# A change to a kernel

A Trainium2 kernel in Tile. Each change is traced through the code before it is run; then its result is given, and at the end why.

## The inputs

From the reference program:

~~~python
D_MODEL = 1024
BATCH = 1
SEQ = 512
DEPTH = 1
HEAD_DIM = 64
FOX_HEADS = 4
RWKV_HEADS = 8
MOBA_HEADS = 4
FOX_W = FOX_HEADS * HEAD_DIM
RWKV_W = RWKV_HEADS * HEAD_DIM
MOBA_W = MOBA_HEADS * HEAD_DIM
D_MIX = FOX_W + RWKV_W + MOBA_W
DECAY_LORA = 64
AAA_LORA = 64
GATE_LORA = 128
MOBA_BLOCK = 256
MOBA_TOPK = 3
FOX_Q_BLOCK = 128
MOBA_Q_BLOCK = 64
D_FF = 2816
CONV_W = 3
NORM_EPS = 1e-6
GN_EPS = 64e-5
FOX_COLS = 3 * FOX_W + FOX_HEADS
RWKV_COLS = 3 * RWKV_W + DECAY_LORA + AAA_LORA + GATE_LORA
MOBA_COLS = 3 * MOBA_W
D_IN = FOX_COLS + RWKV_COLS + MOBA_COLS
RWKV_SPLITS = [RWKV_W, 2 * RWKV_W, 3 * RWKV_W, 3 * RWKV_W + DECAY_LORA, 3 * RWKV_W + DECAY_LORA + AAA_LORA]
kernel_name = "hymba_style_fox_rwkv7_moba_hybrid"
_first_inputs = setup_inputs
~~~

The reference program's inputs, by name, type and shape:

~~~text
x: float32 [1, 512, 1024]
c: float32 [1, 1024]
w_mod: float32 [1, 1024, 6144]
b_mod: float32 [1, 6144]
norm_mix: float32 [1, 1024]
w_in: float32 [1, 1024, 3332]
fox_f_bias: float32 [1, 4]
rwkv_mu: float32 [1, 1792]
rwkv_w0: float32 [1, 512]
rwkv_w2: float32 [1, 64, 512]
rwkv_a0: float32 [1, 512]
rwkv_a2: float32 [1, 64, 512]
rwkv_g2: float32 [1, 128, 512]
rwkv_k_k: float32 [1, 512]
rwkv_k_a: float32 [1, 512]
rwkv_r_k: float32 [1, 8, 64]
rwkv_ln_w: float32 [1, 512]
rwkv_ln_b: float32 [1, 512]
w_out: float32 [1, 1024, 1024]
norm_ffn: float32 [1, 1024]
w_up: float32 [1, 1024, 5632]
conv_w: float32 [1, 3, 5632]
conv_b: float32 [1, 5632]
w_down: float32 [1, 2816, 1024]
norm_final: float32 [1024]
~~~

## The kernel

This version passes the check below. Parts that the changes do not touch are left out, as marked.

~~~python
import itertools
import math
from contextlib import ExitStack
import concourse.bass as bass
import concourse.tile as tile
from concourse import mybir
from concourse._compat import with_exitstack
from concourse.masks import make_identity
F32 = mybir.dt.float32
F32R = mybir.dt.float32r
BF16 = mybir.dt.bfloat16
AF = mybir.ActivationFunctionType
OP = mybir.AluOpType
AX = mybir.AxisListType
PSUM = bass.MemoryType.PSUM
P = 128
T = 512
D = 1024
NK = D // P
NT = T // P
HD = 64
C = 64
NC_ = T // C
D_FF = 2816
NF = D_FF // P
NORM_EPS = 1e-6
GN_EPS = 64e-5
KAPPA = math.exp(-0.5)
NEG = -1e30
WCOLS = 520
VECS = (("c", 8), ("b_mod", 48), ("norm_mix", 8), ("mu", 14), ("w0", 4), ("a0", 4), ("k_k", 4), ("k_a", 4), ("r_k", 4),
        ("ln_w", 4), ("ln_b", 4), ("norm_ffn", 8))
MENG = {mybir.EngineType.PE}
PRI = 600
PRI0 = 100
SIDE = 1
VT = "ch"
G1, G2, G3, A1, A2 = 3, 1, 1, 2, 0
KV = 4
RJ = 2
WM = 5
PB = 3
V3 = "pv"
FP = 2
SH = 0
UPW = 3
TM = 8
FG = 2
UP2 = 3
XP = 9
MG = [2, 2, 2, 2, 2, 2, 2, 2]
PAT = ['a1', 'a1', '1', '']
PENG = ['PE', 'Activation']
HV0 = 1
HV1 = 0
HV2 = 0
FR0 = 4
FR1 = 1
FR2 = 1
GLJ = 1
G4 = 4
F1 = 1
F2 = (2, 2, 2, 0)
LEAD = (3, 4)
KO = 1
MP = ['', '2', '2']
PT = 3
GE = 3
SQ = 3
WARM = 4
CL = 4
CR = 1
CF = 13
CM = 8
LW = 6
PRI2 = 200
FILLS = [1,2,2,2,0,2,2,2,2,3,3,1,2,2,1,1,3,0,1,2,3]
ENGINES = {mybir.EngineType.PE, mybir.EngineType.DVE, mybir.EngineType.Activation, mybir.EngineType.Pool,
           mybir.EngineType.SP}
class Feed:
    def __init__(self, stage, split, ahead):
        self.stage, self.split, self.ahead = stage, split, ahead
        self.chunks, self.staged, self.ready, self.pos, self.sub = [], 0, 0, 0, 0
        self.ws = {}
        self.side, self.count = [], 0
    def add(self, load, units, name, ready=None):
        self.chunks.append((load, units, name, ready))
    def step(self):
        with self.ahead():
            while self.ready < min(len(self.chunks), self.pos + 3):
                if self.staged == self.ready:
                    self.fetch()
                if self.ws[self.ready]:
                    self.ws[self.ready] = self.split(self.ws[self.ready])
                self.ready += 1
            while self.staged < min(len(self.chunks), self.ready + 3):
                self.fetch()
        units = self.chunks[self.pos][1]
        units[self.sub](self.ws[self.pos])
        self.count += 1
        if self.side and self.count % SIDE == 0:
            self.side.pop(0)()
        self.sub += 1
        if self.sub == len(units):
            del self.ws[self.pos]
            self.pos, self.sub = self.pos + 1, 0
    def fetch(self):
        load = self.chunks[self.staged][0]
        self.ws[self.staged] = load and self.stage(*load)
        self.staged += 1
    def run(self, n):
        while n > 0 and self.pos < len(self.chunks):
            ready = self.chunks[self.pos][3]
            if ready and not ready():
                return
            self.step()
            n -= 1
    def until(self, name):
        while any(c[2] == name for c in self.chunks[self.pos:]):
            self.step()
@with_exitstack
def hybrid_trunk(ctx, tc, x, vecs, convs, mod_cols, mod_gates, in_first, in_cols, in_fox, in_moba, fox_f_bias, lora,
                 rwkv_g2, w_out, w_up, w_down, norm_final, out):
    nc = tc.nc
    mm = nc.tensor.matmul
    V, S, G = nc.vector, nc.scalar, nc.gpsimd
    dma = nc.sync.dma_start
    H = [slice(0, 64), slice(64, 128)]
    def c3(ap):
        return ap.rearrange("p (c t) -> p c t", t=C)
    def f32(ap):
        return ap.bitcast(F32)
    consts = ctx.enter_context(tc.tile_pool(name="consts", bufs=1))
    hbuf = ctx.enter_context(tc.tile_pool(name="hbuf", bufs=1))
    wpool = ctx.enter_context(tc.tile_pool(name="wpool", bufs=3))
    rows = ctx.enter_context(ExitStack())
    rp = rows.enter_context(tc.tile_pool(name="rows", bufs=1))
    sp = rows.enter_context(tc.tile_pool(name="start", bufs=1))
    vrows = rp.tile([sum(n for _, n in VECS), P], F32, name="vrows")
    dma(vrows, vecs)
    xs = sp.tile([P, NT, D], F32, name="xs")
    for i in range(NT):
        dma(xs[:, i, :], x[0, i * P:(i + 1) * P, :])
    vrows2 = rp.tile([88, 2, P], F32, name="vrows2")
    row = {name: sum(n for _, n in VECS[:i]) for i, (name, _) in enumerate(VECS)}
    ident = consts.tile([P, P], F32, name="ident")
    make_identity(nc, ident)
    ones32 = consts.tile([P, 1], F32, name="ones32")
    V.memset(ones32, 1.0)
    ones = consts.tile([P, P], F32R, name="ones")
    V.tensor_copy(ones, ones32.to_broadcast([P, P]))
    eps = consts.tile([P, 2], F32, name="eps")
    V.memset(eps[:, 0:1], NORM_EPS)
    V.memset(eps[:, 1:2], GN_EPS)
    ind = consts.tile([P, 32], F32, name="ind")
# ... lines 156 to 158 left out
    rest = consts.tile([P, 1], F32, name="rest")
# ... lines 160 to 163 left out
    ind64 = consts.tile([P, 32], F32, name="ind64")
    V.tensor_scalar(ind64, ind, 1.0 / HD, None, op0=OP.mult)
    indR = consts.tile([P, P], F32R, name="indR")
    vec1 = consts.tile([P, sum(n for _, n in VECS)], F32, name="vec1")
    vec2 = consts.tile([P, 2, 88], F32, name="vec2")
    omu = consts.tile([P, 14], F32, name="omu")
    omka = consts.tile([P, 4], F32, name="omka")
    def col(name, i):
        return vec1[:, row[name] + i:row[name] + i + 1]
    ps = ctx.enter_context(tc.tile_pool(name="ps", bufs=1, space=PSUM))
    chain = [ExitStack()]
    chp = [chain[0].enter_context(tc.tile_pool(name="chp", bufs=1, space=PSUM))]
    def bank(tag, shape=(P, T)):
        pool = chp[0] if tag == "ch" else ps
        return pool.tile(list(shape), F32, name=tag, tag=tag, bufs={"mm": 2, "at": 2, "ch": 3, "pv": 1}[tag])
    wpools = [(wpool, 3)]
    turn, hv = [0], [0]
    def stage_w(src, nkt=1):
        st = wpool.tile([P, WCOLS], F32, name="w_st", bufs=3)
        n = src.shape[1]
        dma(st[:, :n], src)
        return st, nkt, n
    def split_w(staged, share=0):
        st, nkt, n = staged
        pool, bufs = wpools[0] if len(wpools) == 1 or turn[0] % sum(b for _, b in wpools) < 3 else wpools[1]
        turn[0] += 1
        hi = pool.tile([P, WCOLS], F32R, name="w_hi", bufs=bufs)
        lo = pool.tile([P, WCOLS], F32R, name="w_lo", bufs=bufs)
        (V.tensor_copy if hv[0] else S.copy)(hi[:, :n], st[:, :n])
        e = V if share and turn[0] % share == 0 else G
        e.tensor_tensor(lo[:, :n], st[:, :n], f32(hi[:, :n]), op=OP.subtract)
        return [z[:, :n].rearrange("p (k n) -> p k n", k=nkt) for z in (hi, lo)]
    def load_w(src, nkt=1, share=0):
        return split_w(stage_w(src, nkt), share)
    hT_hi = hbuf.tile([P, NK, T], F32R, name="h_hi")
    hT_lo = hbuf.tile([P, NK, T], F32R, name="h_lo")
    BKT = hbuf.tile([P, 4, 8, P], F32, name="BKT", tag="x1")
    cact = consts.tile([P, NK], F32, name="cact")
    ss = sp.tile([P, NT], F32, name="ss")
    rs = sp.tile([P, NT], F32, name="rs")
    junk = sp.tile([P, D], F32, name="junk")
    xn = sp.tile([P, NT, D], F32, name="xn")
    xT = sp.tile([P, NK, T], F32, name="xT")
    cB = consts.tile([P, D], F32, name="cB")
    acc = sp.tile([P, NK, 2], F32, name="acc")
    md = sp.tile([P, NK, 2], F32, name="md")
    wm, ws, wk = {}, {}, {}
    NFIRST = 7
    FW = NFIRST * P
    def x_cols(i):
        for g in range(2):
            pt = bank(("mm", "at", "ch", "ch")[2 * (i % 2) + g], [P, 4, P])
            for e in range(4):
                nc.tensor.transpose(pt[:, e, :], xn[:, i, (4 * g + e) * P:(4 * g + e + 1) * P], ident)
            (S.copy if i > 0 else V.tensor_copy)(xT[:, 4 * g:4 * g + 4, P * i:P * i + P], pt)
    def mod_load(k):
        if k < NK:
            wm[k] = sp.tile([P, 2, D], F32, name="wm", bufs=4)
            for z in range(2):
                dma(wm[k][:, z, :], mod_cols[0, k, :, z, :])
    def mod_acc(k):
        for z in range(2):
            w = wm[k][:, z, :]
            V.scalar_tensor_tensor(w, w, 1.0, cB, op0=OP.mult, op1=OP.mult, accum_out=acc[:, k, z:z + 1])
    def first_load(k):
        if k < NK:
            ws[k] = sp.tile([P, FW], F32, name="ws", bufs=3)
            dma(ws[k], in_first[k])
    def first_split(k):
        hi = sp.tile([P, FW], F32R, name="whi", bufs=3)
        lo = sp.tile([P, FW], F32R, name="wlo", bufs=3)
        S.copy(hi, ws[k])
        V.tensor_tensor(lo, ws[k], f32(hi), op=OP.subtract)
        wk[k] = hi, lo
    hs = {}
    def modulate(k):
        S.activation(md[:, k, 0:1], acc[:, k, 0:1], AF.Identity, scale=col("norm_mix", k), bias=col("b_mod", 8 + k))
        S.activation(md[:, k, 1:2], acc[:, k, 1:2], AF.Identity, bias=col("b_mod", k))
        hs[k] = sp.tile([P, T], F32, name="h", bufs=2)
        S.activation(hs[k], xT[:, k, :], AF.Identity, scale=md[:, k, 0:1], bias=md[:, k, 1:2])
        S.copy(hT_hi[:, k, :], hs[k])
    def modulate_lo(k):
        V.tensor_tensor(hT_lo[:, k, :], hs.pop(k), f32(hT_hi[:, k, :]), op=OP.subtract)
    pri = [PRI0]
    feed = Feed(stage_w, split_w, lambda: tc.high_priority(offset=pri[0]))
    with tc.manual_schedule(engines=ENGINES):
        mod_load(0)
        first_load(0)
        for k in range(1, 4):
            mod_load(k)
            if k < 3:
                first_load(k)
        dma(vrows2, convs)
        S.activation(cact, eps[:, 0:1].to_broadcast([P, NK]), AF.Silu)
        pv = bank("pv")
# ... lines 259 to 262 left out
        V.tensor_copy(vec1, pv[:, :n])
        V.tensor_scalar(omu, vec1[:, row["mu"]:row["mu"] + 14], -1.0, 1.0, op0=OP.mult, op1=OP.add)
        V.tensor_scalar(omka, vec1[:, row["k_a"]:row["k_a"] + 4], -1.0, 1.0, op0=OP.mult, op1=OP.add)
        b8 = slice(row["b_mod"] + 8, row["b_mod"] + 16)
        V.scalar_tensor_tensor(vec1[:, b8], vec1[:, b8], 1.0, vec1[:, row["norm_mix"]:row["norm_mix"] + 8],
                               op0=OP.add, op1=OP.mult)
        pc = [bank("at") for z in range(2)]
        for k in range(NK):
            mm(pc[k // 4][:, P * (k % 4):P * (k % 4) + P], cact[:, k:k + 1].to_broadcast([P, P]), ident,
               start=True, stop=True)
        V.tensor_copy(cB[:, 0:T], pc[0])
        for i in range(NT):
# ... lines 275 to 286 left out
        for i in range(WARM):
            mm(idle, ident, xs[:, 0, 0:T], start=True, stop=True)
        first = [bank(t) for t in ("mm", "mm", "at", "at", "ch", "ch", "ch")]
        for k in range(NK):
# ... lines 291 to 305 left out
            if k > 4:
                feed.ws[k - 5] = split_w(feed.ws[k - 5])
                feed.ready += 1
            if k == KV:
                pv2 = bank("pv", [P, 2, 88])
                for i in range(2):
                    nc.tensor.transpose(pv2[:, i, :], vrows2[:, i, :], ident[:88, :88])
            elif k == KV + 1:
                V.tensor_copy(vec2, pv2)
                pi = bank("pv", [P, T])
                nc.tensor.transpose(pi[0:32, 0:P], ind, ident)
            elif k == KV + 2:
                for j in range(4):
                    V.tensor_copy(indR[32 * j:32 * j + 32, :], pi[0:32, 0:P])
            hi, lo = wk[k]
            for w, h, last in ((hi, hT_hi, False), (lo, hT_hi, False), (hi, hT_lo, True)):
                for j in range(NFIRST):
                    mm(first[j], w[:, P * j:P * j + P], h[:, k, :], start=k == 0 and w is hi and not last,
                       stop=k == NK - 1 and last)
    rows.close()
    mix = ctx.enter_context(ExitStack())
    mc = mix.enter_context(tc.tile_pool(name="mc", bufs=1))
    identb = mc.tile([P, P], BF16, name="identb")
    V.tensor_copy(identb, ident)
    cmask = mc.tile([P, P], BF16, name="cmask")
    G.memset(cmask, 0.0)
    G.affine_select(out=cmask, in_=cmask, compare_op=OP.is_ge, fill=NEG, base=0, pattern=[[-1, P]],
                    channel_multiplier=1)
    sgl = mc.tile([P, T], F32, name="sgl")
    def gate_bias(i):
        i0 = P * (row["b_mod"] + i)
        return vecs.rearrange("r p -> (r p)")[None, i0:i0 + D].to_broadcast([P, D])
    g1b = consts.tile([P, D], F32, name="g1b")
    dma(g1b, gate_bias(16))
    mod2 = consts.tile([P, 2, NK], F32, name="mod2")
    acc2 = consts.tile([P, 2, NK, 2], F32, name="acc2")
    maccs = {}
    def gate_steps(g, half, new_tile, new_w):
        def step(k):
            wm = new_w()
            dma(wm, mod_gates[g, half, k])
            if k == 0:
                maccs[g, half] = new_tile()
            m = maccs[g, half]
            if k == 0:
                V.tensor_scalar(m, wm, cact[:, 0:1], None, op0=OP.mult)
            else:
                V.scalar_tensor_tensor(m, wm, cact[:, k:k + 1], m, op0=OP.mult, op1=OP.add)
        return [lambda k=k: step(k) for k in range(NK)]
    def gate_parts(g, half, new_tile):
        m = maccs[g, half]
        hi, lo = maccs[g, half] = [new_tile(F32R) for i in range(2)]
        V.tensor_copy(hi, m)
        V.tensor_tensor(lo, m, f32(hi), op=OP.subtract)
    def gate_end(g, half, pt, dst):
        for i in range(2):
            mm(pt, ones, maccs[g, half][i], start=i == 0, stop=i == 1)
        d = dst[:, T * half:T * half + T]
        V.tensor_add(d, d, pt)
    def mod2_steps(new_w):
        def step(k, z, half):
            cols = slice(T * half, T * half + T)
            wm = new_w()
            dma(wm, mod_cols[1, k, :, z, cols])
            V.scalar_tensor_tensor(wm, wm, 1.0, cB[:, cols], op0=OP.mult, op1=OP.mult,
                                   accum_out=acc2[:, z, k, half:half + 1])
        return [lambda k=k, z=z, half=half: step(k, z, half) for k in range(NK) for z in range(2) for half in range(2)]
    def mod2_end():
        V.tensor_tensor(mod2, acc2[:, :, :, 0], acc2[:, :, :, 1], op=OP.add)
        b0 = row["b_mod"]
        V.tensor_add(mod2[:, 1, :], mod2[:, 1, :], vec1[:, b0 + 24:b0 + 32])
        V.tensor_add(mod2[:, 0, :], mod2[:, 0, :], vec1[:, b0 + 32:b0 + 40])
        n0 = row["norm_ffn"]
        V.scalar_tensor_tensor(mod2[:, 0, :], mod2[:, 0, :], 1.0, vec1[:, n0:n0 + 8], op0=OP.add, op1=OP.mult)
    PE = mybir.EngineType.PE
    def add_proj(tile, evac, name=None, tag="mm", ready=None):
        out = []
        def unit(q, z):
            def run(w):
                if q == 0 and z == 0:
                    out.append(bank(tag))
                k = 4 * q + z
                hi, lo = w
                mm(out[0], hi[:, z, :], hT_hi[:, k, :], start=k == 0, stop=False)
                mm(out[0], hi[:, z, :], hT_lo[:, k, :], start=False, stop=False)
                mm(out[0], lo[:, z, :], hT_hi[:, k, :], start=False, stop=k == NK - 1)
                if k == NK - 1:
                    evac(out[0])
            return run
# ... lines 395 to 416 left out
    with mix:
        p1 = mix.enter_context(tc.tile_pool(name="p1", bufs=1))
        AG = p1.tile([P, 2, 4, 8, 128], F32, name="AG")
        KR = p1.tile([P, 4, 8, 2, 64], F32, name="KR")
        PC = p1.tile([P, 4, 8], F32, name="PC")
        AA = p1.tile([P, 4, 8, 32], F32, name="AA")
        bon = p1.tile([P, T], F32R, name="bon")
        vt = {}
        def mix_evac(pz, i, out):
            if len(out.shape) == 3:
                S.activation(out, c3(pz), AF.Copy, scale=omu[:, i:i + 1])
                for d, e in (((slice(0, 8), slice(1, C)), (slice(0, 8), slice(0, C - 1))),
                             ((slice(1, 8), slice(0, 1)), (slice(0, 7), slice(C - 1, C)))):
                    o = out[:, d[0], d[1]]
                    V.scalar_tensor_tensor(o, c3(pz)[:, e[0], e[1]], col("mu", i), o, op0=OP.mult, op1=OP.add)
            else:
                S.activation(out, pz, AF.Copy, scale=omu[:, i:i + 1])
                V.scalar_tensor_tensor(out[:, 1:], pz[:, 0:T - 1], col("mu", i), out[:, 1:], op0=OP.mult, op1=OP.add)
        def v_evac(j):
            def run(pz):
                vt[j] = p1.tile([P, T], F32, name="kv", bufs=4)
                mix_evac(pz, 8 + j, vt[j])
            return run
        def block(par, blk):
            return slice(64 * par + 32 * blk, 64 * par + 32 * blk + 32)
        def two_parts(out, hi, x):
            V.tensor_copy(hi, x)
            V.scalar_tensor_tensor(out, f32(hi), rest, x, op0=OP.mult, op1=OP.add)
        def spread(out, j, x):
            r32 = slice(32 * j, 32 * j + 32)
            mm(out, indR[r32, :], x[r32], start=True, stop=True)
        with tc.tile_pool(name="prep", bufs=1) as pp:
            w2a2 = pp.tile([P, T], F32, name="w2a2", tag="BK1")
            dma(w2a2, lora)
            w2a2r = pp.tile([P, 2, T], F32R, name="w2a2r", tag="BK0")
            V.tensor_copy(w2a2r[:, 0, :], w2a2)
            G.tensor_tensor(w2a2r[:, 1, :], w2a2, f32(w2a2r[:, 0, :]), op=OP.subtract)
            reset = pp.tile([P, T], F32, name="reset", tag="BKs")
            V.memset(reset, 1.0)
            V.memset(reset[:, 0::64], 0.0)
            mask = pp.tile([P, 2, 64], F32, name="mask")
# ... lines 458 to 462 left out
            def r_evac(j, pz):
                mix_evac(pz, j, KR[:, j, :, 1, :])
# ... lines 465 to 472 left out
            def k_evac(j):
                vt[j] = p1.tile([P, T], F32, name="kv", bufs=4)
                mix_evac(first[2 + j], 4 + j, vt[j])
            def k_square(j):
                sq[j] = pp.tile([P, T], F32, name="sq", bufs=SQ)
                S.activation(sq[j], vt[j], AF.Square, scale=col("k_k", j))
                mm(pss[32 * j:32 * j + 32, :], ind, sq[j], start=True, stop=True)
                if j < 3:
                    feed.run(FR2)
            wa = pp.tile([P, T], F32, name="wa", tag="P3")
            nrm = pp.tile([P, T], F32, name="nrm1", tag="BK2")
            nrm_p = pp.tile([P, 2, T], F32R, name="nrm_p", tag="BK3")
# ... lines 485 to 488 left out
            war = [pp.tile([P, T], F32R, name=f"wa{i}", tag=f"P{i}") for i in range(2)]
# ... lines 490 to 493 left out
            for j in range(4):
                if j == GLJ:
                    gl = pp.tile([P, T], F32, name="gl", tag="nrm")
# ... lines 497 to 502 left out
            def norms():
                S.activation(nrm, pss, AF.Sqrt)
                V.tensor_scalar(nrm, nrm, 1e-12, None, op0=OP.max)
                V.reciprocal(nrm, nrm)
                two_parts(nrm_p[:, 1, :], nrm_p[:, 0, :], nrm)
# ... lines 508 to 512 left out
            for j in range(4):
                sv[j] = pp.tile([P, T], F32, name=f"s{j}")
                av[j] = pp.tile([P, T], F32, name=f"a{j}")
# ... lines 516 to 522 left out
            for j in range(4):
                L = sv[j]
                Pv[j] = pp.tile([P, 8, 65], F32, name=f"P{j}")
# ... lines 526 to 533 left out
            def norm_cols(j):
                pnr[j] = bank("at", [P, T])
                spread(pnr[j], j, nrm_p[:, 1, :])
            def k_prep(j):
                kk[j] = pp.tile([P, T], F32, name="kk", bufs=1)
                V.scalar_tensor_tensor(kk[j], kt[j], col("k_k", j), pnr[j], op0=OP.mult, op1=OP.mult)
                t1 = pp.tile([P, T], F32, name="t1", tag="sq", bufs=SQ)
# ... lines 541 to 544 left out
                BK[j] = pp.tile([P, 8, 3, 64], F32, name=f"BK{j}")
                V.tensor_tensor(BK[j][:, :, 0, :], c3(av[j]), c3(sv[j]), op=OP.mult)
                rk[j] = pp.tile([P, T], F32, name="sq", bufs=SQ)
# ... lines 548 to 552 left out
            def k_cols(j, q):
# ... lines 554 to 556 left out
                BKs = pp.tile([P, 4, 3, 64], F32, name="BKs")
# ... lines 558 to 567 left out
            def r_prep(j):
                mm(pbn[32 * j:32 * j + 32, :], ind, rk[j], start=True, stop=True)
            def grams(j, par):
                r = slice(64 * par, 64 * par + 64)
                for q in range(2):
                    pg = bank("ch" if q else "at", [P, 4, 2, 64])
                    for z in range(4):
                        mm(pg[:, z, :, :], BK[j][r, 4 * q + z, par:par + 2, :], KR[r, j, 4 * q + z, :, :],
                           start=True, stop=True)
                    V.tensor_tensor(AG[:, par, j, 4 * q:4 * q + 4, :].rearrange("p c (a t) -> p c a t", a=2), pg,
                                    mask[:, None, :, :].to_broadcast([P, 4, 2, 64]), op=OP.mult)
                for blk in range(2):
                    b = block(par, blk)
                    S.copy(AA[b, j], AG[b, par, j, :, 32 * blk:32 * blk + 32])
# ... lines 582 to 589 left out
            for j in range(4):
                r_prep(j)
                if j == 3:
                    two_parts(bon, pp.tile([P, T], F32R, name="bon_hi", tag="sq", bufs=SQ), pbn)
# ... lines 594 to 604 left out
        p2 = mix.enter_context(tc.tile_pool(name="p2", bufs=1))
        ya = [p2.tile([P, T], F32, name=f"ya{i}") for i in range(2)]
        fv = p2.tile([P, NT, 256], F32, name="fv")
        mv = p2.tile([P, NT, 256], F32, name="mv")
        fz = p2.tile([P, NT, 4], F32, name="fz")
        TT = p2.tile([P, 4, 8, 64], F32, name="TT")
        fb = p2.tile([4, 1], F32, name="fb")
        dma(fb, fox_f_bias)
        FF = p1.tile([36, T], F32, name="FF")
        qk = {}
        def fv_evac(i, ps):
            S.copy(fv[:, i, :], ps[:, 0:256])
            S.copy(fz[:, i, :], ps[:, 256:260])
        def part(name):
            return p2.tile([P, T], F32R, name=name)
        def split_head(pz, w, h, a, b):
            r, o = H[h], H[1 - h]
            if w == "q":
                S.activation(a[r], pz[r], AF.Copy, scale=0.125)
                G.tensor_copy(a[o], f32(a[r]))
                V.scalar_tensor_tensor(b[r], pz[r], 0.125, f32(a[r]), op0=OP.mult, op1=OP.subtract)
            else:
                S.copy(a[r], pz[r])
                V.tensor_tensor(a[o], pz[r], f32(a[r]), op=OP.subtract)
                if b:
                    G.tensor_copy(b[r], f32(a[r]))
            return a, b or a
        def fox_evac(w, pair):
            def run(pz):
                for h in range(2):
                    t = qk[0, pair, w, h] = p2.tile([66, T], F32, name=f"f{w}{h}")
                    G.memset(t[64:66, :], 1.0)
                    r = 64 if w == "q" else 65
                    f0 = (0 if w == "q" else 32) + 2 * pair + h
                    gates.append((t[r:r + 1, :], FF[f0:f0 + 1, :]))
                    S.activation(t[0:64, :], pz[H[h], :], AF.Copy, scale=0.125 if w == "q" else 1.0)
                if pair:
                    put_gates()
            return run
        gates = []
        def put_gates():
            while gates:
                dma(*gates.pop(0))
        def moba_evac(w, pair):
            def run(pz):
                b = part("mqb") if w == "q" else None
                for h in range(2):
                    qk[1, pair, w, h] = split_head(pz, w, h, part(f"m{w}{h}"), b)
            return run
        def add_qk(kind, pair, ready=None):
            for z, w in enumerate("qk"):
                add_proj(7 + 4 * kind + 2 * pair + z, (fox_evac, moba_evac)[kind](w, pair), f"qk{kind}{pair}",
                         ready=ready)
# ... lines 658 to 666 left out
        def rows(ap):
            return ap.rearrange("p j c t -> p t (j c)")
        TTx = p1.tile([P, 4, 8, 32], F32, name="TTx", tag="AA")
        TTd = p2.tile([P, 4, 8, 32], F32, name="TTd")
        with tc.tile_pool(name="bounce", bufs=1) as bp, tc.tile_pool(name="abp", bufs=1, space=PSUM) as abp, \
                tc.manual_schedule(engines={mybir.EngineType.DVE}):
            Ab = abp.tile([P, 32, 32], F32, name="Ab")
            tmp = abp.tile([P, T], F32, name="tmp")
            Tb = bp.tile([P, 32, 32], F32, name="Tb")
# ... lines 676 to 679 left out
            fl = [p2.tile([4, T], F32, name=n, tag=n) for n in ("mq0", "mk0", "mq1")]
            G.memset(fl[2], 1.0)
            for s in range(31):
# ... lines 683 to 695 left out
                if s == CF + 4:
# ... lines 697 to 699 left out
                    S.activation(p2.tile([4, 1], F32, name="e0"), fl[1][:, 0:1], AF.Exp)
# ... lines 701 to 710 left out
        chp[0] = ctx.enter_context(tc.tile_pool(name="chp2", bufs=1, space=PSUM))
# ... lines 712 to 738 left out
        sm = mix.enter_context(tc.tile_pool(name="sm", bufs=1))
        vs = {}
        def w_m():
            return sm.tile([P, T], F32, name="w_m", bufs=WM)
        def m_part(dt):
            return sm.tile([P, T], dt, name="m_part", bufs=2)
        def macc2():
            return consts.tile([P, T], F32, name="macc", tag="cB")
        cmat = mc.tile([P, P], F32, name="cmat")
# ... lines 748 to 751 left out
        NH = 256
        def v_tiles(i):
            pt = bank(VT, [P, 4, P])
            for j in range(4):
                mm(pt[:, j, :], vt[j][:, P * i:P * i + P], cmat, start=True, stop=True)
            for e in range(2):
                cc = 2 * i + e
                vs[cc] = p2.tile([P, 2, 4, 64], F32, name="vs", bufs=3)
                S.copy(vs[cc][H[1], 0], pt[H[e], :, 0:64])
                S.copy(vs[cc][H[0], 1], pt[H[e], :, 64:128])
                if cc == 0:
                    G.memset(vs[cc][H[0], 0], 0.0)
                    G.memset(vs[cc][H[1], 1], 0.0)
        def y_group(hf, j):
            return KR[:, j, 4 * hf:4 * hf + 4, 1, :]
        rsd, gn_done = {}, set()
        def squares(hf, j):
            return KR[:, j, 4 * hf:4 * hf + 4, 0, :]
        def gn_var(hf):
            pvar = bank("ch", [P, T])
            for j in range(4):
                mm(pvar[32 * j:32 * j + 32, :NH], ind64, squares(hf, j), start=True, stop=True)
            sd = p2.tile([P, NH], F32, name="sd", tag="xm")
            S.activation(sd, pvar[:, :NH], AF.Sqrt, bias=eps[:, 1:2])
            V.reciprocal(sd, sd)
            rsd[hf] = p2.tile([P, 2, NH], F32R, name="rsd", tag="vs", bufs=3)
            two_parts(rsd[hf][:, 1], rsd[hf][:, 0], sd)
        def bonus(j):
            pr = bank("ch", [P, T])
            spread(pr, j, bon)
            V.tensor_tensor(vt[j], vt[j], pr, op=OP.mult)
        def gn_apply(hf, j):
            tok = slice(NH * hf, NH * hf + NH)
            dv = y_group(hf, j)
            pr = bank("ch", [P, 2, NH])
            spread(pr[:, 0, :], j, rsd[hf][:, 1])
            mm(pr[:, 1, :], g2w[0][:, P * j:P * j + P], sgl[:, tok], start=True, stop=True)
            V.tensor_tensor(dv, dv, c3(pr[:, 0, :]), op=OP.mult)
            V.scalar_tensor_tensor(dv, dv, col("ln_w", j), c3(vt[j][:, tok]), op0=OP.mult, op1=OP.add)
            V.scalar_tensor_tensor(dv, dv, col("ln_b", j), c3(pr[:, 1, :]), op0=OP.add, op1=OP.mult)
            if j == 3:
                gn_done.add(hf)
        yT = []
        accs0 = []
        wo3 = w_out[0].rearrange("(kt p) n -> kt p n", p=P)
        worder = (2, 3, 4, 5, 0, 6, 1, 7)
        def put_y(k, src, sl=slice(0, T), three=False):
            f = c3 if three else (lambda z: z)
            S.copy(f(yT[0][:, k, sl]), src)
            G.tensor_tensor(f(yT[1][:, k, sl]), src, f(f32(yT[0][:, k, sl])), op=OP.subtract)
        done, put = set(), set()
        def flush_y():
            for n in sorted(done - put) if yT else ():
                put_y(worder[4 + n], ya[n])
                put.add(n)
        def out_start(w):
            yT.extend([hbuf.tile([P, NK, T], F32R, name="h_hi"), hbuf.tile([P, NK, T], F32R, name="h_lo")])
            accs0.extend([bank(t) for t in ("mm", "mm", "ch", "ch")])
            for j in range(4):
                for hf in range(2):
                    put_y(2 + j, y_group(hf, j), slice(NH * hf, NH * hf + NH), True)
            flush_y()
        def out_step(w, n, i):
            k, tok = worder[n], slice(P * i, P * i + P)
            hi, lo = w
            mm(accs0[i], yT[0][:, k, tok], hi[:, 0, :], start=n == 0, stop=False)
            mm(accs0[i], yT[0][:, k, tok], lo[:, 0, :], start=False, stop=False)
            mm(accs0[i], yT[1][:, k, tok], hi[:, 0, :], start=False, stop=n == NK - 1)
        accs1, kept = [], []
        def out_step1(w, n, i):
            k, tok = worder[n], slice(P * i, P * i + P)
            hi, lo = w
            mm(accs1[i], yT[0][:, k, tok], hi[:, 0, :], start=n == 0, stop=False)
            mm(accs1[i], yT[0][:, k, tok], lo[:, 0, :], start=False, stop=False)
            mm(accs1[i], yT[1][:, k, tok], hi[:, 0, :], start=False, stop=n == NK - 1)
        feed.add(None, [out_start], "yT", lambda: 1 in gn_done)
        for n in range(NK):
            feed.add((wo3[worder[n], :, 0:T], 1),
                     [lambda w, n=n, i=i: out_step(w, n, i) for i in range(NT)], f"o{n}",
                     lambda n=n: n < 4 or n - 4 in done)
        for n in range(NK):
            feed.add((wo3[worder[n], :, T:], 1),
                     [lambda w, n=n, i=i: out_step1(w, n, i) for i in range(NT)] if n < 4 else [kept.append], f"q{n}", lambda: accs1)
        for f in range(FG):
            for z in (f, f + NF):
                for q in range(2):
                    feed.add((w_up[z, q], 4), [kept.append], "up")
        class Att:
            def __init__(self, kind, pair):
                self.kind, self.pair = kind, pair
                self.vt, self.v0 = ((fv, mv)[kind], P * pair)
                self.po = None
        units = [(a, i, h) for a in (Att(0, 0), Att(1, 0), Att(0, 1), Att(1, 1)) for i in range(NT) for h in range(2)]
        soft, trans, turn_bank = {}, {}, ["mm"]
        def scores(u):
            a, i, h = units[u]
            if i == 0 and h == 0:
                feed.until(f"qk{a.kind}{a.pair}")
            n, tok = P * (i + 1), slice(P * i, P * i + P)
            s_ps = bank("at", [P, T])
            q, k = [qk[a.kind, a.pair, w, h] for w in "qk"]
            if a.kind == 0:
                mm(s_ps[:, :n], q[:, tok], k[:, :n], start=True, stop=False)
            else:
                mm(s_ps[:, :n], q[0][:, tok], k[0][:, :n], start=True, stop=False)
                mm(s_ps[:, :n], q[1][H[h], tok], k[1][H[h], :n], start=False, stop=False)
            mm(s_ps[:, P * i:n], identb, cmask, start=False, stop=True)
            scored[0] += 1
            mx = sm.tile([P, 3], F32, name="mx", bufs=4)
            V.reduce_max(mx[:, 0:1], s_ps[:, :n], axis=AX.X, negate=True)
            pr = soft[u] = sm.tile([P, T], F32, name="pr", bufs=PB)
            S.activation(pr[:, :n], s_ps[:, :n], AF.Exp, bias=mx[:, 0:1], accum_out=mx[:, 1:2])
            V.reciprocal(mx[:, 2:3], mx[:, 1:2])
            V.tensor_scalar(pr[:, :n], pr[:, :n], mx[:, 2:3], None, op0=OP.mult)
        def turn_p(u):
            a, i, h = units[u]
            n = P * (i + 1)
            tp = bank(turn_bank[0])
            for z in range(i + 1):
                nc.tensor.transpose(tp[:, P * z:P * z + P], soft[u][:, P * z:P * z + P], ident)
            pt = trans[u] = sm.tile([P, T], F32, name="ptr", bufs=PT)
            (V.tensor_copy if h else S.copy)(pt[:, :n], tp[:, :n])
        def apply_v(u):
            a, i, h = units[u]
            if not h:
                return
            tok = slice(P * i, P * i + P)
            if a.po is None:
                a.po = bank("pv", [P, T])
            for z in range(i + 1):
# ... lines 882 to 884 left out
            if i == NT - 1:
                n = u // 8
                done.add(n)
                if n < 3:
                    if n == 2:
                        ya.append(p2.tile([P, T], F32, name="ya2", tag="vs", bufs=3))
                    S.copy(ya[n], a.po)
                    flush_y()
                else:
                    S.copy(yT[0][:, 7, :], a.po)
                    V.tensor_tensor(yT[1][:, 7, :], a.po, f32(yT[0][:, 7, :]), op=OP.subtract)
        def attention():
            for u in range(len(units) + 3):
                if u < len(units):
                    scores(u)
                if 2 <= u < len(units) + 2:
                    turn_p(u - 2)
                yield
                if u >= 3:
                    apply_v(u - 3)
        steps = attention()
        def att(n=1):
            for _ in range(n):
                next(steps, None)
        def fill(what):
            for z in what:
                if z == "a":
                    att()
                else:
                    feed.run(int(z))
# ... lines 915 to 927 left out
        for cc in range(NC_):
            if cc == 6:
                g2w.append(p2.tile([P, T], F32, name="g2w", tag="vs", bufs=3))
                dma(g2w[0], rwkv_g2)
            px = bank("ch", [P, 4, 64])
            for j in range(4):
                for par in range(2):
                    mm(px[H[par], j, :], AG[:, par, j, cc, 0:64], vs[cc][:, par, j, :], start=True, stop=True)
            xm = p2.tile([P, 4, 64], F32, name="xm", bufs=1)
            S.activation(xm, px, AF.Copy, scale=-1.0)
            py = bank("ch", [P, 4, 64])
            for j in range(4):
                for par in range(2):
                    mm(py[H[par], j, :], vs[cc][H[par], par, j, :], KR[H[par], j, cc, 1, :], start=j == 0, stop=False)
            if cc < NC_ - 1:
                mp = p2.tile([P, 4, 64], F32, name="mp", bufs=1)
# ... lines 944 to 946 left out
            fill(PAT[0])
            pu = bank("ch", [P, 4, 64])
            for j in range(4):
                for par in range(2):
                    mm(pu[H[par], j, :], TT[H[par], j, cc, :], xm[H[par], j, :], start=True, stop=True)
            S.copy(vs[cc][H[0], 0], pu[H[0]])
            V.tensor_copy(vs[cc][H[1], 1], pu[H[1]])
            if cc < NC_ - 1 and cc % 2 == 1:
                v_tiles(cc // 2 + 1)
            fill(PAT[1])
            if cc < NC_ - 1:
                pn = bank("ch", [P, 4, 64])
                for j in range(4):
                    for par in range(2):
                        mm(pn[H[par], j, :], BKT[:, j, cc, 64 * par:64 * par + 64], vs[cc][:, par, j, :],
                           start=True, stop=True)
                for par in range(2):
                    V.tensor_tensor(vs[cc + 1][H[par], par], pn[H[par]], mp[H[par]], op=OP.add)
            for j in range(4):
                for par in range(2):
                    mm(py[H[par], j, :], vs[cc][:, par, j, :], AG[:, par, j, cc, 64:128], start=False, stop=j == 3)
            fill(PAT[2])
            S.copy(KR[:, :, cc, 1, :], py)
            (V if cc == NC_ - 1 else G).tensor_tensor(KR[:, :, cc, 0, :], KR[:, :, cc, 1, :], KR[:, :, cc, 1, :], op=OP.mult)
            if cc > 5:
# ... lines 972 to 987 left out
        x1 = hbuf.tile([P, NT, D], F32, name="x1")
        for i in range(NT):
            dma(x1[:, i, :], x[0, i * P:(i + 1) * P, :])
        for n in FILLS:
            att()
# ... lines 993 to 996 left out
    late = ctx.enter_context(tc.tile_pool(name="late", bufs=1))
    g2b = consts.tile([P, D], F32, name="g2b", tag="cB")
    h2_hi = late.tile([P, NK, T], F32R, name="h2_hi")
    h2_lo = late.tile([P, NK, T], F32R, name="h2_lo")
    def tm(dt=F32):
        return late.tile([P, T], dt, name="tm", bufs=TM)
    sumsq = late.tile([P, NT, 4], F32, name="sumsq")
    def half_sum(i):
        V.tensor_scalar(sumsq[:, i, 2:3], sumsq[:, i, 0:1], 1.0 / D, NORM_EPS, op0=OP.mult, op1=OP.add)
    def inv_rms(i):
        st = sumsq[:, i, :]
        S.activation(st[:, 3:4], st[:, 1:2], AF.Sqrt, scale=1.0 / D, bias=st[:, 2:3])
        V.reciprocal(st[:, 3:4], st[:, 3:4])
        return st[:, 3:4]
    def square(i, nh, junk):
        S.activation(junk, x1[:, i, T * nh:T * nh + T], AF.Square, accum_out=sumsq[:, i, nh:nh + 1])
    def down(acc, x_hi, x_lo, w3, order, tail, nh):
        cols = slice(T * nh, T * nh + T)
        def step(i, n, w):
            tok = slice(P * i, P * i + P)
            hi, lo = w
            k = order[n]
            mm(acc[i], x_hi(k)[:, tok], hi[:, 0, :], start=n == 0, stop=False)
            mm(acc[i], x_hi(k)[:, tok], lo[:, 0, :], start=False, stop=False)
            mm(acc[i], x_lo(k)[:, tok], hi[:, 0, :], start=False, stop=n == len(order) - 1)
        def weights(n):
            return load_w(w3[order[n], :, cols], 1, 2)
        last = len(order) - tail
        for n in range(last):
            w = weights(n)
            for i in range(NT):
                step(i, n, w)
        ws = {n: weights(n) for n in range(last, len(order))}
        def finish(i):
            for n in ws:
                step(i, n, ws[n])
        return finish
    def add_gated(acc, i, nh, gate):
        cols = slice(T * nh, T * nh + T)
        V.tensor_tensor(acc, acc, gate[:, cols], op=OP.mult)
        V.tensor_tensor(x1[:, i, cols], x1[:, i, cols], acc, op=OP.add)
        square(i, nh, acc)
    xn = {}
    def norm2_rows(i):
        rstd = inv_rms(i)
        for nh in range(2):
            xn[i, nh] = tm()
            V.tensor_scalar(xn[i, nh], x1[:, i, T * nh:T * nh + T], rstd, None, op0=OP.mult)
    def norm2_cols(i):
        for nh in range(2):
            pt = bank("mm")
            for z in range(4):
                nc.tensor.transpose(pt[:, P * z:P * z + P], xn[i, nh][:, P * z:P * z + P], ident)
            t = tm()
            for z in range(4):
                k = 4 * nh + z
                if nh:
                    V.tensor_scalar(t[:, P * z:P * z + P], pt[:, P * z:P * z + P], mod2[:, 0, k:k + 1], mod2[:, 1, k:k + 1],
                                    op0=OP.mult, op1=OP.add)
                else:
                    S.activation(t[:, P * z:P * z + P], pt[:, P * z:P * z + P], AF.Identity,
                                 scale=mod2[:, 0, k:k + 1], bias=mod2[:, 1, k:k + 1])
            tok = slice(P * i, P * i + P)
            t3 = t.rearrange("p (z q) -> p z q", z=4)
            S.copy(h2_hi[:, 4 * nh:4 * nh + 4, tok], t3)
            G.tensor_tensor(h2_lo[:, 4 * nh:4 * nh + 4, tok], t3, f32(h2_hi[:, 4 * nh:4 * nh + 4, tok]), op=OP.subtract)
    LATE = ctx.enter_context(ExitStack())
    LATE.enter_context(tc.manual_schedule(engines=ENGINES))
    accs1.extend(bank(t) for t in ("at", "at", "ch", "pv"))
    wpools.append((late, LW))
    feed.split = lambda st: split_w(st, SH)
    S.activation(sumsq[:, 0, 3:4], eps[:, 0:1], AF.Sqrt)
    feed.run(16)
    for i in range(NT):
        feed.run(1)
        add_gated(accs0[i], i, 0, g1b)
        half_sum(i)
    feed.run(UPW)
    def tail(i, *ks):
        for n in ks:
            out_step1(kept[n - 4], n, i)
    def norm2_sum(i):
        add_gated(accs1[i], i, 1, g1b)
        norm2_rows(i)
    tail(0, 4, 5, 6, 7)
    norm2_sum(0)
    tail(1, 4, 5, 6, 7)
    norm2_sum(1)
    tail(2, 4, 5, 6, 7)
    norm2_cols(0)
    tail(3, 4, 5, 6)
    norm2_cols(1)
    tail(3, 7)
    norm2_sum(2)
    norm2_sum(3)
    feed.run(UP2)
    a_hi = [hbuf.tile([P, NK, T], F32R, name="h_hi"), late.tile([P, NF - NK, T], F32R, name="a_hi")]
    a_lo = [hbuf.tile([P, NK, T], F32R, name="h_lo"), late.tile([P, NF - NK, T], F32R, name="a_lo")]
    def act_tile(arr, f):
        return arr[0][:, f, :] if f < NK else arr[1][:, f - NK, :]
    def cvec(w, f):
        n = 44 * w + f
        return vec2[:, n // 88, n % 88:n % 88 + 1]
    ring = itertools.cycle(("mm", "ch", "at", "mm", "ch", "at", "pv", "ch"))
    def up_weights(f):
        return [load_w(w_up[f, q], 4) for q in range(2)]
    def up(pu, w, tok):
        for k in range(NK):
            hi, lo = w[k // 4]
            mm(pu[:, tok], hi[:, k % 4, :], h2_hi[:, k, tok], start=k == 0, stop=False)
            mm(pu[:, tok], lo[:, k % 4, :], h2_hi[:, k, tok], start=False, stop=False)
        for k in range(NK):
            mm(pu[:, tok], w[k // 4][0][:, k % 4, :], h2_lo[:, k, tok], start=False, stop=k == NK - 1)
    def conv(pu, f):
        u = tm()
        S.activation(u, pu, AF.Identity, scale=cvec(2, f), bias=cvec(3, f))
        V.scalar_tensor_tensor(u[:, 1:], pu[:, 0:T - 1], cvec(1, f), u[:, 1:], op0=OP.mult, op1=OP.add)
        V.scalar_tensor_tensor(u[:, 2:], pu[:, 0:T - 2], cvec(0, f), u[:, 2:], op0=OP.mult, op1=OP.add)
        return u
    for f in range(NF):
        if f == 0:
            pfirst = [bank(t) for t in ("ch", "ch", "at", "at")[:2 * FG]]
            for h in range(2):
                for n, pu in enumerate(pfirst):
                    feed.run(max(0, 6 + 2 * n - len(kept)))
                    up(pu, kept[4 + 2 * n:6 + 2 * n], slice(256 * h, 256 * h + 256))
                    if h == 0 and n < 2:
                        norm2_cols(2 + n)
            us = [conv(pu, n // 2 + NF * (n % 2)) for n, pu in enumerate(pfirst[:2])]
        elif f < FG:
            us = [conv(pu, f + NF * n) for n, pu in enumerate(pfirst[2 * f:2 * f + 2])]
        else:
            us = []
            for z in (f, f + NF):
                pu = bank(next(ring))
                up(pu, up_weights(z), slice(0, T))
                us.append(conv(pu, z))
        ug, uv = us
        if f == 0:
            LATE.close()
            mixers.close()
        S.activation(ug, ug, AF.Silu)
        V.tensor_tensor(uv, ug, uv, op=OP.mult)
        S.copy(act_tile(a_hi, f), uv)
        V.tensor_tensor(act_tile(a_lo, f), uv, f32(act_tile(a_hi, f)), op=OP.subtract)
        if f == 2:
            dma(g2b, gate_bias(40))
            nfb = consts.tile([P, D], F32, name="nfb", tag="g1b")
            dma(nfb, norm_final[None, :].to_broadcast([P, D]))
        if f in (4, 8):
            for g in gate_steps(1, f // 8, tm, tm):
                g()
        if f in (6, 10):
            gate_parts(1, f // 10, tm)
        if f in (7, 11):
            gate_end(1, f // 11, bank(next(ring)), g2b)
    wd3 = w_down[0].rearrange("(kt p) n -> kt p n", p=P)
    for nh in range(2):
        acc = [bank(next(ring)) for i in range(NT)]
        down_tail = down(acc, lambda k: act_tile(a_hi, k), lambda k: act_tile(a_lo, k), wd3, tuple(range(NF)),
                         6 * nh, nh)
        for i in range(NT):
            down_tail(i)
            add_gated(acc[i], i, nh, g2b)
            if nh == 0:
                half_sum(i)
                G.tensor_tensor(x1[:, i, 0:T], x1[:, i, 0:T], nfb[:, 0:T], op=OP.mult)
            else:
                rstd = inv_rms(i)
                S.activation(x1[:, i, 0:T], x1[:, i, 0:T], AF.Copy, scale=rstd)
                V.scalar_tensor_tensor(x1[:, i, T:], x1[:, i, T:], rstd, nfb[:, T:], op0=OP.mult, op1=OP.mult)
                for z in range(2):
                    dma(out[0, P * i:P * i + P, T * z:T * z + T], x1[:, i, T * z:T * z + T])
def _arrays(inputs):
    import numpy as np
    a = {n: np.asarray(v)[0] if n not in ("x", "norm_final") else np.asarray(v) for n, v in inputs.items()}
    RW, MB = 772, 2564
    vec = {n: a[n if n in a else "rwkv_" + n].reshape(-1, P) for n, _ in VECS}
    cw = np.concatenate([a["conv_w"].reshape(-1, P), a["conv_b"].reshape(-1, P)])
    parts = a["w_mod"].T.reshape(6, NK, P, D)
    gates = a["w_mod"].reshape(NK, P, 6, 2, T)
    w_in = a["w_in"]
    def k_tiles(cols, nkt):
        w = w_in[:, cols]
        n = w.shape[1]
        return w.reshape(NK // nkt, nkt, P, n).transpose(0, 2, 1, 3).reshape(NK // nkt, P, nkt * n)
    def tiles(*starts):
        return np.concatenate([np.arange(s, s + P) for s in starts])
    first = tiles(RW + 1536, RW + 1664, RW + 512, RW + 640, RW + 768, RW + 896, RW)
    one = [RW + P * j for j in (1, 2, 3)] + [RW + 1024 + P * j for j in range(4)]
    one += [kind + n0 + P * pair for kind in (0, MB) for pair in range(2) for n0 in (0, 256)]
    up = a["w_up"].reshape(2, 4, P, 2 * NF, P)
    out = {
        "x": a["x"],
        "vecs": np.concatenate([vec[n] for n, _ in VECS]),
        "convs": np.stack([cw[:88], cw[88:]], axis=1),
        "mod_cols": np.stack([np.stack([parts[1], parts[0]], 2), np.stack([parts[4], parts[3]], 2)]),
        "mod_gates": np.stack([gates[:, :, g].transpose(2, 0, 1, 3) for g in (2, 5)]),
        "in_first": k_tiles(first, 1),
# ... lines 1196 to 1201 left out
        "w_out": a["w_out"][None],
        "w_up": up.transpose(3, 0, 2, 1, 4).reshape(2 * NF, 2, P, 4 * P),
        "w_down": a["w_down"][None],
        "norm_final": a["norm_final"],
    }
    return {n: np.ascontiguousarray(v) for n, v in out.items()}
def kernel(**inputs):
    import concourse.bacc as _bacc
    from concourse.bass_utils import run_bass_kernel_spmd as _run
    nc = _bacc.Bacc("TRN2", target_bir_lowering=False, num_devices=1, dynamic_dma_scratch_size=1024)
    arrays, args = {}, []
    for name, a in _arrays(inputs).items():
        arrays[f"in_{name}_dram"] = a
        args.append(nc.dram_tensor(f"in_{name}_dram", a.shape, mybir.dt.from_np(a.dtype), kind="ExternalInput").ap())
    args.append(nc.dram_tensor("out_0_dram", (1, T, D), F32, kind="ExternalOutput").ap())
# ... lines 1217 to 1221 left out
~~~

## The check

Each version is built for the chip and then run in the instruction-level simulator with its race detector on. The run must end, and the outputs must be finite and agree with the reference within bounds. A version can fail by a data race, a semaphore race, a deadlock, NaN or inf, wrong values, a read of memory that it has not written, or a refusal by the build. The simulator fills memory that was never written with NaN and refuses most reads of bytes that still belong to an earlier tile. Tile gives a tile its slot at its first write; tiles of one tag take their slots in the order in which the code first writes them, while other ready work may be reordered; a deadlock over slots is found when the kernel is built.

## Change 1, to the kernel above

~~~diff
--- before.py
+++ after.py
@@ -66,13 +66,15 @@
 MP = ['', '2', '2']
 PT = 3
 GE = 3
+SEVEN = (5, 6, 8, 9, 11, 12, 14, 15, 17)
+NA = 18
 SQ = 3
 WARM = 4
 CL = 4
 CR = 1
 CF = 13
 CM = 8
-LW = 6
+LW = 4
 PRI2 = 200
 FILLS = [1,2,2,2,0,2,2,2,2,3,3,1,2,2,1,1,3,0,1,2,3]
 ENGINES = {mybir.EngineType.PE, mybir.EngineType.DVE, mybir.EngineType.Activation, mybir.EngineType.Pool,
@@ -1090,10 +1092,66 @@
     norm2_sum(2)
     norm2_sum(3)
     feed.run(UP2)
-    a_hi = [hbuf.tile([P, NK, T], F32R, name="h_hi"), late.tile([P, NF - NK, T], F32R, name="a_hi")]
-    a_lo = [hbuf.tile([P, NK, T], F32R, name="h_lo"), late.tile([P, NF - NK, T], F32R, name="a_lo")]
+    a_hi = [hbuf.tile([P, NK, T], F32R, name="h_hi"), late.tile([P, NA - NK, T], F32R, name="a_hi")]
+    a_lo = [hbuf.tile([P, NK, T], F32R, name="h_lo"), late.tile([P, NA - NK, T], F32R, name="a_lo")]
+    sums = [late.tile([P, 2, 4, 256], F32R, name=n) for n in ("sum1", "sum2", "a_hi2", "a_lo2")]
     def act_tile(arr, f):
-        return arr[0][:, f, :] if f < NK else arr[1][:, f - NK, :]
+        if f == NA and len(arr) == 2:
+            arr.append(late.tile([P, NF - NA, T], F32R, name="a_hi2" if arr is a_hi else "a_lo2"))
+        return arr[0][:, f, :] if f < NK else arr[1][:, f - NK, :] if f < NA else arr[2][:, f - NA, :]
+    def half_sums(c):
+        x = {}
+        for q in range(2):
+            for h in range(2):
+                x[q, h] = tm().rearrange("p (k t) -> p k t", k=2)
+                part = (slice(0, P), slice(4 * q + 2 * c, 4 * q + 2 * c + 2), slice(256 * h, 256 * h + 256))
+                (V if h else G).tensor_tensor(x[q, h], f32(h2_hi[part]), f32(h2_lo[part]), op=OP.add)
+        t1, t3, t2, t4 = x[0, 0], x[0, 1], x[1, 1], x[1, 0]
+        V.tensor_tensor(t1, x[0, 1], x[0, 0], op=OP.subtract)
+        V.tensor_tensor(t3, x[1, 1], x[0, 1], op=OP.subtract)
+        V.tensor_tensor(t2, x[1, 1], t1, op=OP.subtract)
+        V.tensor_tensor(t4, x[1, 0], t2, op=OP.subtract)
+        for z, t in zip(sums, (t1, t2, t3, t4)):
+            S.copy(z[:, 0, 2 * c:2 * c + 2, :], t)
+            G.tensor_tensor(z[:, 1, 2 * c:2 * c + 2, :], t, f32(z[:, 0, 2 * c:2 * c + 2, :]), op=OP.subtract)
+    def up_seven(f, pu):
+        st = {}
+        for z, q in ((0, 0), (1, 0), (1, 1), (0, 1)):
+            st[z, q] = late.tile([P, T], F32, name="w_st4", bufs=4)
+            dma(st[z, q], w_up[f + NF * z, q])
+        def parts(x):
+            return split_w((x, 4, T), 2)
+        def product(o, w, x, start, stop):
+            hi, lo = w
+            for k in range(4):
+                mm(o, hi[:, k, :], x[0][k], start=start and k == 0, stop=False)
+                mm(o, lo[:, k, :], x[0][k], start=False, stop=False)
+            for k in range(4):
+                mm(o, hi[:, k, :], x[1][k], start=False, stop=stop and k == 3)
+        def tokens(q, h):
+            return [[z[:, 4 * q + k, 256 * h:256 * h + 256] for k in range(4)] for z in (h2_hi, h2_lo)]
+        def combined(n):
+            return [[sums[n][:, i, k, :] for k in range(4)] for i in range(2)]
+        h0, h1 = slice(0, 256), slice(256, 512)
+        a11, a12, a21, a22 = st[0, 0], st[0, 1], st[1, 0], st[1, 1]
+        snap, snap5 = tm(), tm()
+        product(pu[1][:, h0], parts(a11), tokens(0, 0), True, True)
+        S.copy(snap[:, h0], pu[1][:, h0])
+        V.tensor_tensor(a11, a11, a21, op=OP.subtract)
+        V.tensor_tensor(a21, a21, a22, op=OP.add)
+        w22 = parts(a22)
+        product(pu[0][:, h0], parts(a12), tokens(1, 0), True, True)
+        V.tensor_tensor(a22, a22, a11, op=OP.subtract)
+        product(pu[1][:, h0], parts(a22), combined(1), False, True)
+        S.copy(snap[:, h1], pu[1][:, h0])
+        V.tensor_tensor(a12, a12, a22, op=OP.subtract)
+        product(pu[0][:, h1], parts(a21), combined(0), True, True)
+        S.copy(snap5[:, h0], pu[0][:, h1])
+        product(pu[1][:, h0], parts(a11), combined(2), False, True)
+        V.tensor_tensor(pu[1][:, h1], pu[1][:, h0], snap5[:, h0], op=OP.add)
+        product(pu[0][:, h1], parts(a12), tokens(1, 1), False, True)
+        V.tensor_tensor(pu[0], pu[0], snap, op=OP.add)
+        product(pu[1][:, h0], w22, combined(3), False, True)
     def cvec(w, f):
         n = 44 * w + f
         return vec2[:, n // 88, n % 88:n % 88 + 1]
@@ -1125,12 +1183,18 @@
             us = [conv(pu, n // 2 + NF * (n % 2)) for n, pu in enumerate(pfirst[:2])]
         elif f < FG:
             us = [conv(pu, f + NF * n) for n, pu in enumerate(pfirst[2 * f:2 * f + 2])]
+        elif f in SEVEN:
+            pu = [bank(next(ring)) for z in range(2)]
+            up_seven(f, pu)
+            us = [conv(pu[z], f + NF * z) for z in range(2)]
         else:
             us = []
             for z in (f, f + NF):
                 pu = bank(next(ring))
                 up(pu, up_weights(z), slice(0, T))
                 us.append(conv(pu, z))
+        if f in (2, 3):
+            half_sums(f - 2)
         ug, uv = us
         if f == 0:
             LATE.close()
~~~

### Trace

1. Hunks, in order.
 - Constants: `SEVEN`, `NA = 18` added, and `LW` goes from 6 to 4. `LW` is the buffer count of `w_hi`/`w_lo` in pool `late`, used through `wpools.append((late, LW))`.
 - `a_hi`/`a_lo` shrink to `NA - NK` = 10 columns. New tags `sum1`, `sum2`, `a_hi2`, `a_lo2` hold `[P, 2, 4, 256]`. `act_tile` adds a third tile from f = 18.
 - `half_sums(c)`: four `tm` tiles, writes to `sums`.
 - `up_seven`: tag `w_st4` (4 buffers), two `tm` snapshots, seven products into two PSUM banks.
 - f loop: `elif f in SEVEN`, and `half_sums` after the convolutions of f = 2, 3.

2. Is the algebra of `up_seven` right? Let A be the weights and B the tokens.
 - `t1` = B12-B11, `t3` = B22-B12, `t2` = B22-t1, `t4` = B21-t2. Each overwritten tile was read for the last time beforehand.
 - Weights: `a11` becomes A11-A21, `a21` becomes A21+A22, `a22` becomes A22-A11+A21, `a12` becomes A12 minus that.
 - `pu[1][:, h0]` goes P1, then U2 = P1+P6, then U3 = U2+P7, then U3 + A22·t4 = C21.
 - `pu[1][:, h1]` = U3+P5 = C22.
 - `pu[0]` = P2 | P5+P3, plus `snap` = P1 | U2, gives C11 | C12. This is Winograd's form, so the values agree.

3. Do the start flags wipe a partial sum? The Trainium skill's PSUM page says a first matmul clears the written bits of the whole 2 KiB bank, not the data.
 - In `pu[0]`, h0 starts and finishes as P2. Then h1 starts with `True`, clearing the bits of h0, but no later matmul adds to h0. P3 accumulates onto h1, whose bits P5 set.
 - `pu[1]` has one start only, and its h1 is written by the Vector engine alone. `V.tensor_tensor(pu[1][:, h1], pu[1][:, h0], snap5[:, h0], op=OP.add)` has one PSUM input. No loss here.

4. Are the new operands legal and written first? `sums` are F32R, written by `S.copy` and `G.tensor_tensor` from SBUF, and `G` never sees PSUM. `half_sums(0)` fills k columns 0:2 at f = 2 and `half_sums(1)` fills 2:4 at f = 3; the first reader is f = 5. `a_hi2` as an activation tile is created at f = 18, after the last `SEVEN` entry, 17, has read `sums[2]` and `sums[3]`. Both tiles of the tag are 8192 bytes.

5. Does the space hold? Per partition, padded to 32 bytes.
 - consts about 11584; hbuf 3·16384 = 49152; wpool 9·2080 = 18720.
 - late: h2 32768, tm 16384, sumsq 64, a_hi/a_lo 2·20480 = 40960, sums 32768, w_hi/w_lo 8·2080 = 16640, w_st4 8192, together 147776.
 - Sum about 227232. The limit is about 229376 less the 1024 in `dynamic_dma_scratch_size=1024`, or about 223 KiB. It fits by about 1.1 KB, provided the omitted lines add no tile that stays live here.

6. Do `tm` slots run out? At f = 2, two `us` plus four `x` make 6 of 8. At f = 11, `hi`/`lo` of the gate (2), snapshots (2) and `conv` (2) make 6 of 8. PSUM neighbours in `ring` always have different tags. These close.

7. Are enough `w_hi`/`w_lo` slots left after `LW = 4`? `split_w` picks `wpool` (3) or `late` (4): 7 slots per tag, formerly 9. The tiles held at once must be counted.
 - `feed.run(16)` consumes q0..q3, four units each.
 - `step` splits `while self.ready < min(len(self.chunks), self.pos + 3)`, so the chunk at `pos` and the two after it are split before the unit runs.
 - The q4..q7 chunks have `[kept.append]`: their weights stay until `tail`. The "up" chunks are `for f in range(FG)`, z two, q two: 8 chunks, all kept.
 - `for i in range(NT): ... feed.run(1)` keeps q4..q7. `feed.run(UPW)` with 3 keeps up0..up2, and its last step has split up to up4.
 - Live before any `tail`: q4..q7 and up0..up4, 9 tiles. That is exactly 3 + 6 in the earlier version, and two more than 3 + 4.

8. Can the splits of up3 and up4 simply be late? They are traced before `tail(0, 4, 5, 6, 7)`, within `LATE.enter_context(tc.manual_schedule(engines=ENGINES))`, and `ENGINES` names all five. Each split begins with `S.copy` (or `V.tensor_copy`) into a new `w_hi`. It needs a slot freed by q4..q7.
 - q4 is last read in `tail(3, 4, 5, 6)`, which stands on the tensor engine behind `norm2_cols(0)`.
 - `norm2_cols(0)` transposes `xn[0, nh]`, which needs `inv_rms(0)`: an `S.activation` and `V.reciprocal`, traced after the splits.
 - So Scalar (or Vector) stands at the split, the tensor engine stands at the transpose, and each needs the other.

9. Might manual scheduling allow those to be passed, since `ahead` raises priority? Even granting that, the next count must hold. `feed.run(UP2)` with 3 keeps up3..up5 and splits up to up7. The loop at f = 0 is `for h in range(2): for n, pu in enumerate(pfirst)`, using `kept[4 + 2 * n:6 + 2 * n]`.
 - h = 0, n = 0 reads up0, up1; n = 1 reads up2, up3; n = 2 reads up4, up5; n = 3 reads up6, up7.
 - up0 is read again at h = 1, n = 0, so its slot is free only afterwards.
 - At h = 0, n = 3, eight tiles must be live, against seven slots. up7 waits for up0's release, which follows a matmul placed behind the one that needs up7. In written tensor-engine order this is also a cycle.

10. Can the pool choice help? `turn[0] % sum(...) < 3` only distributes tiles between the same 3 + 4 slots. `hi` and `lo` views live inside those tiles, so no copy frees them early. `up_seven` itself keeps only `w22` across other splits and would fit in seven.

11. Weighing: the products, flags, tags and space close. The riskiest new arithmetic access, `pu[1][:, h1]`, is sound. What fails is the lowered `LW`: nine kept split weights before `tail`, then eight before the first release, with seven slots. Slots are assigned at first write and the schedule here is manual for every engine, so the wait closes on itself. The forecast is a slot deadlock, found when the kernel is built. The remaining doubt is how strictly manual scheduling keeps code order.

Verdict before the run: it deadlocks (chance of passing: 6 in 100).

### Result

The version deadlocked.

~~~text
DeadlockException: Deadlock detected!
Tile nfb_4337 (needed by I-4338, InstDMACopy from kernel.py::1209) is waiting for a slot of tag 'g1b' of pool 'consts' (bufs=1); all of that tag's slots are held by g1b_582.
Tile w_st4_4703 (needed by I-4704, InstDMACopy from kernel.py::1121) is waiting for a slot of tag 'w_st4' (without tag= or offset=, a tile's tag is its name) of pool 'late' (bufs=4); all of that tag's slots are held by w_st4_4558, w_st4_4560, w_st4_4562, w_st4_4564.
Tile w_hi_3796 (needed by I-3798, InstTensorCopy from kernel.py::194) is waiting for a slot of tag 'w_hi' (without tag= or offset=, a tile's tag is its name) of pool 'wpool' (bufs=3); all of that tag's slots are held by w_hi_3714, w_hi_3732, w_hi_3790.
Tile w_st_3800 (needed by I-3801, InstDMACopy from kernel.py::186) is waiting for a slot of tag 'w_st' (without tag= or offset=, a tile's tag is its name) of pool 'wpool' (bufs=3); all of that tag's slots are held by w_st_3774, w_st_3784, w_st_3794.
If the tiles on a line above must be live at the same time, raise bufs= for their tag or give some of them another tag.
  line 1281, in kernel: with tile.TileContext(nc) as tc:
~~~

## Trying a fix

Steps 7 to 9 found it: `w_hi_3796` is likely up3, held off in `wpool` by 3714 (q4), 3732 (q5) and 3790 (up2); the other lines follow. With no space for `LW = 6`, seven slots require fewer kept splits, before `tail` and at f = 0.

~~~diff
--- before.py
+++ after.py
@@ -44,7 +44,7 @@
 FP = 2
 SH = 0
-UPW = 3
+UPW = 1
 TM = 8
-FG = 2
+FG = 1
 UP2 = 3
 XP = 9
~~~

Before `tail`, q4..q7 and up0..up2 are seven, and any seven consecutive turns fall three to `wpool` and four to `late`. up3 is split after the tails, when q4 is free; f = 0 then needs only up0..up3. f = 1 takes the ordinary path, and `ring` starts two banks earlier, with neighbours still on different tags. Space is unchanged. Doubt remains over left-out lines, the tight 1.1 KB and the seven products, which this deadlock hid. Chance of passing: 80 in 100.

The patched version stopped with an error in the simulator.

~~~text
RuntimeError: I-4564: start=False matmul into ch_4509 outside an open accumulation group in that PSUM bank (none started, already stopped, or the data belongs to another group): missing start=True?
~~~

### A second try, on top of the first

The first fault is gone: the slot deadlock no longer shows, and the message is from the simulator. I-4564 is a `start=False` matmul into `ch_4509`. With `ring` two banks earlier, f = 5 takes "mm" and "ch", so `ch_4509` is likely its `pu[1]`. There P1 is handed `start=True, stop=True`, which closes its group; P6 then arrives with `False, True`, adding to a closed group. P7 and the last product repeat the slip in `pu[1]`, and P3 after P5 in `pu[0]`. Step 3 weighed the starts alone. Merely delaying `stop` would leave `snap` and `snap5` copying from open groups. Each product therefore becomes its own closed group, and the Vector engine adds the partial sums, held in the free half of `snap5` and in `snap`.

~~~diff
--- before.py
+++ after.py
@@ -1143,14 +1143,17 @@
         product(pu[0][:, h0], parts(a12), tokens(1, 0), True, True)
         V.tensor_tensor(a22, a22, a11, op=OP.subtract)
-        product(pu[1][:, h0], parts(a22), combined(1), False, True)
-        S.copy(snap[:, h1], pu[1][:, h0])
+        product(pu[1][:, h0], parts(a22), combined(1), True, True)
+        V.tensor_tensor(snap[:, h1], pu[1][:, h0], snap[:, h0], op=OP.add)
         V.tensor_tensor(a12, a12, a22, op=OP.subtract)
         product(pu[0][:, h1], parts(a21), combined(0), True, True)
         S.copy(snap5[:, h0], pu[0][:, h1])
-        product(pu[1][:, h0], parts(a11), combined(2), False, True)
-        V.tensor_tensor(pu[1][:, h1], pu[1][:, h0], snap5[:, h0], op=OP.add)
-        product(pu[0][:, h1], parts(a12), tokens(1, 1), False, True)
+        product(pu[1][:, h0], parts(a11), combined(2), True, True)
+        V.tensor_tensor(snap5[:, h1], pu[1][:, h0], snap[:, h1], op=OP.add)
+        V.tensor_tensor(snap[:, h1], snap[:, h1], snap5[:, h0], op=OP.add)
+        product(pu[0][:, h1], parts(a12), tokens(1, 1), True, True)
         V.tensor_tensor(pu[0], pu[0], snap, op=OP.add)
-        product(pu[1][:, h0], w22, combined(3), False, True)
+        product(pu[1][:, h0], w22, combined(3), True, True)
+        V.tensor_tensor(pu[1][:, h0], pu[1][:, h0], snap5[:, h1], op=OP.add)
+        V.tensor_tensor(pu[1][:, h1], snap5[:, h1], snap5[:, h0], op=OP.add)
     def cvec(w, f):
         n = 44 * w + f
~~~

Every product now starts and stops its own group, and each half is read only after its stop. U2 is P6 plus P1, U3 is P7 plus U2, and C12 is P3 plus U2 plus P5; C21 and C22 are U3 plus P4 and U3 plus P5. A later start clears bits, not the data of the other half. No tile is added, and each Vector addition has at most one PSUM input. What remains is rounding against the bounds and any fault the stop hid. Chance of passing: 86 in 100.

The patched version passed the check.

The run confirms both patches together: the build orders, no product adds to a stopped group, and the outputs agree; the patched version was not run on a chip, and the second patch was not tested alone. It cures the deadlock, and the group fault for the check. Given up are split weights kept for f = 1 and PSUM addition between products. By size, the `w_st4` slots, idle until f = 5, could instead hold two kept splits; that was not run.

## Why change 1 failed

The rule for the deadlock comes from the code and the message: tiles that stay live until one release need that many slots, unless the release can come before the next split. `LW = 6` protected these lines: 3 + 6 = 9 slots held exactly the nine tiles, q4..q7 and up0..up4, before `tail`.

The second fault has another rule, given by the simulator's message: a `start=False` matmul that passes only the start and stop flags, as here, must fall in an open accumulation group, and `stop=True` closes it. The first kernel's printed chains set `stop` on their last matmul alone. The Trainium skill's PSUM page says that the stop mark has no observable effect on trn2 and that written bits stay set until the next first matmul there. On that page's account the sums would still have accumulated, so there only the checker objects, and the last patch cures that fault for the check.

On a chip. The build stops while the instructions are being ordered, so no program exists and nothing reaches a chip.

The trace in hindsight. The cause of the deadlock was reached. Steps 7 and 8 decided it: step 7 counted the tiles against the slots, and step 8 named the circle through `norm2_cols(0)`. Recounted, the first blocked split is up3, the eighth tile, as step 8 allows. The space total of step 5, 227232 bytes, recounts.

Step 3 weighed the start flags and passed over the stop flags, so step 11's verdict that the flags close does not hold for the check. The deadlock hid this until the first try.

Step 9's second cycle, up7 against up0, follows from the code but was not run; with `FG = 1` there is no up7, so the patched version lacks it. Step 8 left the engine of the copy open, because the lines that set `hv` are left out; the circle holds with either engine. The result settles the doubt in step 11: the ordering did not move past the blocked split.

To carry over. When a change lowers the buffer count of a tag used by a prefetcher, count the tiles kept plus those split ahead before the first release. Then check whether the releasing instruction stands, in manually kept order, behind work that follows the blocked write. When products share an accumulator, follow the stop flags as well as the start flags.
